# Re-interleaving the projection jobs with the S5, indexer-score and top-k generators: new job order, step rates and start/drain indices

A Trainium2 kernel in Tile, reviewed for correctness before it was run.

## The reference

~~~python
import math
import jax, jax.numpy as jnp
from jax import lax
import numpy as np
D_MODEL = 1024
BATCH = 1
SEQ = 1024
DEPTH = 1
CHUNK = 64
QBLK = 128
EPS = 1e-6
NEG = -1e30
SSM_WIDTH = D_MODEL
SSM_GROUP = 16
SSM_GROUPS = SSM_WIDTH // SSM_GROUP
SSM_STATE = 64
DT_MIN = 1e-3
DT_MAX = 1e-1
N_HEADS = 8
HEAD_DIM = 128
N_KV_HEADS = 2
Q_PER_KV = N_HEADS // N_KV_HEADS
ATT_WIDTH = N_HEADS * HEAD_DIM
KV_WIDTH = N_KV_HEADS * HEAD_DIM
IDX_HEADS = 16
IDX_DIM = 64
TOPK_MAX = 256
ROPE_THETA = 500000.0
ATT_ROT = HEAD_DIM // 4
IDX_ROT = IDX_DIM // 4
FFN_HIDDEN = -(-8 * D_MODEL // (3 * 256)) * 256
SPLIT_SIZES = (SSM_WIDTH, ATT_WIDTH, KV_WIDTH, KV_WIDTH, IDX_HEADS * IDX_DIM, IDX_DIM, IDX_HEADS, D_MODEL, D_MODEL)
IN_WIDTH = SSM_WIDTH + ATT_WIDTH + 2 * KV_WIDTH + IDX_HEADS * IDX_DIM + IDX_DIM + IDX_HEADS + 2 * D_MODEL
kernel_name = 'hybrid_s5_dsa_gated_block'
def _split_points():
    pts, acc = [], 0
    for s in SPLIT_SIZES[:-1]:
        acc += s
        pts.append(acc)
    return pts
def _rmsnorm(x, g):
    xf = x.astype(jnp.float32)
    y = xf * lax.rsqrt(jnp.mean(xf * xf, axis=-1, keepdims=True) + EPS)
    return (y * g.astype(jnp.float32)).astype(x.dtype)
def _rope_partial(x, pos, rot_dim):
    half = rot_dim // 2
    inv_freq = ROPE_THETA ** (-jnp.arange(half, dtype=jnp.float32) / half)
    ang = pos.astype(jnp.float32)[:, None] * inv_freq[None, :]
    cos = jnp.cos(ang)[:, None, :]
    sin = jnp.sin(ang)[:, None, :]
    xr = x[..., :rot_dim].astype(jnp.float32)
    x1, x2 = xr[..., :half], xr[..., half:]
    rot = jnp.concatenate([x1 * cos - x2 * sin, x1 * sin + x2 * cos], axis=-1).astype(x.dtype)
    return jnp.concatenate([rot, x[..., rot_dim:]], axis=-1)
def _s5_branch(u, a_re, a_im, log_dt, b_re, b_im, c_re, c_im, d_skip, w_glu):
    bsz, L, _ = u.shape
    f32 = jnp.float32
    uf = u.astype(f32).reshape(bsz, L, SSM_GROUPS, SSM_GROUP)
    dt = jnp.exp(log_dt.astype(f32))[:, None]
    ar = a_re.astype(f32)
    ai = a_im.astype(f32)
    mag = jnp.exp(ar * dt)
    lb_re = mag * jnp.cos(ai * dt)
    lb_im = mag * jnp.sin(ai * dt)
    num_re = lb_re - 1.0
    num_im = lb_im
    den = ar * ar + ai * ai
    f_re = (num_re * ar + num_im * ai) / den
    f_im = (num_im * ar - num_re * ai) / den
    bu_re = jnp.einsum('blgc,gpc->lbgp', uf, b_re.astype(f32))
    bu_im = jnp.einsum('blgc,gpc->lbgp', uf, b_im.astype(f32))
    x_re = f_re * bu_re - f_im * bu_im
    x_im = f_re * bu_im + f_im * bu_re
    shp = (L, 1, SSM_GROUPS, SSM_STATE)
    a_s_re = jnp.broadcast_to(lb_re, shp)
    a_s_im = jnp.broadcast_to(lb_im, shp)
    def combine(e1, e2):
        a1r, a1i, b1r, b1i = e1
        a2r, a2i, b2r, b2i = e2
        return (a2r * a1r - a2i * a1i,
                a2r * a1i + a2i * a1r,
                a2r * b1r - a2i * b1i + b2r,
                a2r * b1i + a2i * b1r + b2i)
    _, _, h_re, h_im = lax.associative_scan(combine, (a_s_re, a_s_im, x_re, x_im), axis=0)
    y = (jnp.einsum('lbgp,gcp->blgc', h_re, c_re.astype(f32))
         - jnp.einsum('lbgp,gcp->blgc', h_im, c_im.astype(f32))
         + d_skip.astype(f32) * uf)
    y = jax.nn.gelu(y.reshape(bsz, L, SSM_WIDTH))
    y = y * jax.nn.sigmoid(y @ w_glu.astype(f32))
    return y.astype(u.dtype)
def _dsa_branch(q, k, v, qi, ki, wi, pos):
    bsz, L, _ = q.shape
    f32 = jnp.float32
    k_sel = min(TOPK_MAX, L // 4)
    nblk = L // QBLK
    q = _rope_partial(q.reshape(bsz, L, N_HEADS, HEAD_DIM), pos, ATT_ROT)
    k = _rope_partial(k.reshape(bsz, L, N_KV_HEADS, HEAD_DIM), pos, ATT_ROT)
    v = v.reshape(bsz, L, N_KV_HEADS, HEAD_DIM)
    qi = _rope_partial(qi.reshape(bsz, L, IDX_HEADS, IDX_DIM), pos, IDX_ROT)
    ki = _rope_partial(ki.reshape(bsz, L, 1, IDX_DIM), pos, IDX_ROT)[:, :, 0].astype(f32)
    key_chunk = pos // CHUNK
    def to_blocks(a):
        return jnp.moveaxis(a.reshape((bsz, nblk, QBLK) + a.shape[2:]), 1, 0)
    def block_fn(args):
        qb, qib, wb, qpos = args
        rel = jnp.einsum('bqhd,bsd->bqhs', qib.astype(f32), ki) * (IDX_DIM ** -0.5)
        score = jnp.einsum('bqhs,bqh->bqs', jax.nn.relu(rel), wb.astype(f32) * (IDX_HEADS ** -0.5))
        allowed = key_chunk[None, :] <= (qpos // CHUNK)[:, None]
        score = jnp.where(allowed[None], score, NEG)
        top_val, top_idx = lax.top_k(score, k_sel)
        valid = top_val > 0.5 * NEG
        kg = jax.vmap(lambda kk, ii: kk[ii])(k, top_idx)
        vg = jax.vmap(lambda vv, ii: vv[ii])(v, top_idx)
        qg = qb.reshape(bsz, QBLK, N_KV_HEADS, Q_PER_KV, HEAD_DIM)
        s = jnp.einsum('bqgrd,bqkgd->bqgrk', qg, kg).astype(f32) * (HEAD_DIM ** -0.5)
        s = jnp.where(valid[:, :, None, None, :], s, NEG)
        p = jax.nn.softmax(s, axis=-1).astype(v.dtype)
        o = jnp.einsum('bqgrk,bqkgd->bqgrd', p, vg)
        return o.reshape(bsz, QBLK, ATT_WIDTH)
    out = lax.map(block_fn, (to_blocks(q), to_blocks(qi), to_blocks(wi), pos.reshape(nblk, QBLK)))
    return jnp.moveaxis(out, 0, 1).reshape(bsz, L, ATT_WIDTH)
def setup_inputs(seed: int = 0) -> dict:
    key = jax.random.key(seed)
    ks = jax.random.split(key, 19)
    f32 = jnp.float32
    G, P, C = SSM_GROUPS, SSM_STATE, SSM_GROUP
    def nrm(k, shape, scale):
        return jax.random.normal(k, shape, f32) * scale
    x = nrm(ks[0], (BATCH, SEQ, D_MODEL), 1.0)
    norm1_g = 1.0 + nrm(ks[1], (DEPTH, D_MODEL), 0.02)
    w_in = nrm(ks[2], (DEPTH, D_MODEL, IN_WIDTH), D_MODEL ** -0.5)
    a_re = -0.5 * jnp.exp(nrm(ks[3], (DEPTH, G, P), 0.02))
    a_im = math.pi * jnp.arange(P, dtype=f32) + nrm(ks[4], (DEPTH, G, P), 0.02)
    log_dt = jax.random.uniform(ks[5], (DEPTH, G), f32, math.log(DT_MIN), math.log(DT_MAX))
    b_re = nrm(ks[6], (DEPTH, G, P, C), (2 * C) ** -0.5)
    b_im = nrm(ks[7], (DEPTH, G, P, C), (2 * C) ** -0.5)
    c_re = nrm(ks[8], (DEPTH, G, C, P), P ** -0.5)
    c_im = nrm(ks[9], (DEPTH, G, C, P), P ** -0.5)
    d_skip = nrm(ks[10], (DEPTH, G, C), 1.0)
    w_glu = nrm(ks[11], (DEPTH, SSM_WIDTH, SSM_WIDTH), SSM_WIDTH ** -0.5)
    w_branch_a = nrm(ks[12], (DEPTH, SSM_WIDTH, D_MODEL), SSM_WIDTH ** -0.5)
    w_branch_b = nrm(ks[13], (DEPTH, ATT_WIDTH, D_MODEL), ATT_WIDTH ** -0.5)
    w_out = nrm(ks[14], (DEPTH, D_MODEL, D_MODEL), D_MODEL ** -0.5)
    norm2_g = 1.0 + nrm(ks[15], (DEPTH, D_MODEL), 0.02)
    w_ffn_in = nrm(ks[16], (DEPTH, D_MODEL, 2 * FFN_HIDDEN), D_MODEL ** -0.5)
    w_ffn_out = nrm(ks[17], (DEPTH, FFN_HIDDEN, D_MODEL), FFN_HIDDEN ** -0.5)
    norm_f_g = 1.0 + nrm(ks[18], (D_MODEL,), 0.02)
    return {'x': x, 'norm1_g': norm1_g, 'w_in': w_in, 'a_re': a_re, 'a_im': a_im, 'log_dt': log_dt,
            'b_re': b_re, 'b_im': b_im, 'c_re': c_re, 'c_im': c_im, 'd_skip': d_skip, 'w_glu': w_glu,
            'w_branch_a': w_branch_a, 'w_branch_b': w_branch_b, 'w_out': w_out, 'norm2_g': norm2_g,
            'w_ffn_in': w_ffn_in, 'w_ffn_out': w_ffn_out, 'norm_f_g': norm_f_g}
def reference(x, norm1_g, w_in, a_re, a_im, log_dt, b_re, b_im, c_re, c_im, d_skip, w_glu,
              w_branch_a, w_branch_b, w_out, norm2_g, w_ffn_in, w_ffn_out, norm_f_g):
    L = x.shape[1]
    pos = jnp.arange(L, dtype=jnp.int32)
    split_pts = _split_points()
    for i in range(DEPTH):
        h = _rmsnorm(x, norm1_g[i])
        proj = h @ w_in[i]
        u, q, k, v, qi, ki, wi, ga, gb = jnp.split(proj, split_pts, axis=-1)
        ya = _s5_branch(u, a_re[i], a_im[i], log_dt[i], b_re[i], b_im[i], c_re[i], c_im[i], d_skip[i], w_glu[i])
        yb = _dsa_branch(q, k, v, qi, ki, wi, pos)
        merged = jax.nn.sigmoid(ga) * (ya @ w_branch_a[i]) + jax.nn.sigmoid(gb) * (yb @ w_branch_b[i])
        x = x + merged @ w_out[i]
        h2 = _rmsnorm(x, norm2_g[i])
        g, up = jnp.split(h2 @ w_ffn_in[i], [FFN_HIDDEN], axis=-1)
        x = x + (jax.nn.silu(g) * up) @ w_ffn_out[i]
    return _rmsnorm(x, norm_f_g)
_drawn_inputs = setup_inputs
def setup_inputs(seed=0):
    import zlib
    import numpy as np
    out = dict(_drawn_inputs(seed))
    spreads = {}
    factors = {'norm1_g': 5.656,
     'a_re': 8.0,
     'a_im': 2.877,
     'log_dt': 2.972,
     'b_re': 4.045,
     'b_im': 4.095,
     'c_re': 4.086,
     'c_im': 4.062,
     'norm2_g': 3.934,
     'norm_f_g': 2.908}
    for name, (base, spread) in spreads.items():
        noise = np.random.default_rng([zlib.crc32(name.encode()), seed]).standard_normal(out[name].shape)
        drawn = base * np.exp(spread * noise) if base else spread * noise
        out[name] = __import__('jax').numpy.asarray(drawn.astype(out[name].dtype))
    for name, factor in factors.items():
        out[name] = (out[name] * factor).astype(out[name].dtype)
    return out
~~~

## The kernel before

This version passed the check below.

Parts that the change does not touch are left out, as marked.

~~~python
import math
from contextlib import ExitStack
import concourse.bass as bass
import concourse.tile as tile
from concourse import mybir
from concourse._compat import with_exitstack
F32 = mybir.dt.float32
F32R = mybir.dt.float32r
I32 = mybir.dt.int32
BF16 = mybir.dt.bfloat16
AF = mybir.ActivationFunctionType
OP = mybir.AluOpType
AX = mybir.AxisListType
PSUM = bass.MemoryType.PSUM
P = 128
D = 1024
L = 1024
KT = 8
EPS = 1e-6
NEG = -1e30
TOPK = 256
NA = 4
QSCALE = 1.0 / math.sqrt(128.0)
TINY = 2.0 ** -126
LIM = -4.9999996974480125e+29
FFN = 2816
FT = FFN // P
T_KI, T_V, T_U, T_Q, T_QI, T_GA, T_GB, T_GLU, T_BRA, T_BRB, T_OUT, T_FFN = (
    0, 3, 5, 13, 21, 29, 37, 45, 53, 61, 69, 77)
C2A, C2B = 0.0019352436065673828, 6.357301884918343e-08
I2PH, I2PL = 0.15911865234375, 3.629074853961356e-05
BRA0 = 28
SSV = 5
GPW = 4
YJ = 28
S5R = (2, 3, 3)
RAWT = None
LATE = (3, 2, 1, 0)
FP = (6, 7)
IDXR = (2, 3, 2, 2)
TK0 = 21
BRA1 = (2,)
BRB0 = 9
PGB = 4
BRB1 = 4
@with_exitstack
def block_kernel(ctx, tc, xT, gv, wk, wfo, rope, s5s, s5b, s5c, ldt, dsk, cst, cm, out):
    nc = tc.nc
    V, S, G, PE, SP = nc.vector, nc.scalar, nc.gpsimd, nc.tensor, nc.sync
    const = ctx.enter_context(tc.tile_pool(name="const", bufs=1))
    dram = ctx.enter_context(tc.tile_pool(name="dram", bufs=1, space=bass.MemoryType.DRAM))
    wp = ctx.enter_context(tc.tile_pool(name="wp", bufs=2))
    pg = ctx.enter_context(tc.tile_pool(name="pg", bufs=PGB, space=PSUM))
    px = ctx.enter_context(tc.tile_pool(name="px", bufs=8 - PGB, space=PSUM))
    gvt = const.tile([P, 3, KT], F32, name="gvt")
    S.dma_start(out=gvt, in_=gv)
    ones = const.tile([P, 1], F32, name="ones")
    V.memset(ones, 1.0)
    warm = const.tile([P, 1], F32, name="warm")
    S.activation(warm, ones, AF.Copy)
    ident = const.tile([P, P], F32, name="ident")
    S.dma_start(out=ident, in_=cst[0])
    def dm(eng, out, in_):
        eng.dma_start(out=out.bitcast(F32), in_=in_.bitcast(F32))
    def r32(ap):
        return ap.bitcast(F32)
    n_w, wx = [0], []
    def load_w(t, kt=KT, src=None, eng=None):
        raw = wp.tile([P, KT, P], F32, tag="raw", name="raw")
        SP.dma_start(out=raw[:, :kt], in_=wk[t] if src is None else src)
        pool = wx[0] if wx and n_w[0] % 3 == 2 else wp
        n_w[0] += 1
        hi = pool.tile([P, KT, P], F32R, tag="whi", name="whi")
        lo = pool.tile([P, KT, P], F32R, tag="wlo", name="wlo")
        (eng or S.copy)(hi[:, :kt], raw[:, :kt])
        V.tensor_tensor(lo[:, :kt], raw[:, :kt], r32(hi[:, :kt]), op=OP.subtract)
        return hi, lo
    POOLW = G.tensor_copy
    def rstd_bcast(pool, ss, dst, cols, keep=None, pool2=None):
        n = (cols.stop - cols.start) // P
        pp, tag = pool2 or (px, "x")
        sm = pp.tile([P, 512], F32, tag=tag, name="ssm")
        for j in range(n):
            PE.matmul(sm[:, j:j + 1], ss[:, cols.start + j * P:cols.start + (j + 1) * P], ones,
                      start=True, stop=True)
        v = pool.tile([P, 8], F32, tag="rs_v", name="rs_v")
        r = pool.tile([P, 8], F32, tag="rs_r", name="rs_r")
        t = pool.tile([P, 8], F32, tag="rs_t", name="rs_t")
        v, r, t = v[:, :n], r[:, :n], t[:, :n]
        V.tensor_scalar(v, sm[:, :n], 1.0 / D, EPS, op0=OP.mult, op1=OP.add)
        S.activation(t, v, AF.Sqrt)
        V.reciprocal(r, t)
        V.tensor_tensor(t, r, r, op=OP.mult)
        V.tensor_tensor(t, t, v, op=OP.mult)
        V.tensor_scalar(t, t, -0.5, 1.5, op0=OP.mult, op1=OP.add)
        V.tensor_tensor(r, r, t, op=OP.mult)
        if keep:
            for o, f in keep:
                V.tensor_scalar(o, r, f, None, op0=OP.mult)
        for j0 in range(0, n, 4):
            w = min(4, n - j0)
            bc = pp.tile([P, 512], F32, tag=tag, name="bc")
            for j in range(w):
                PE.matmul(bc[:, j * P:(j + 1) * P], r[:, j0 + j:j0 + j + 1].to_broadcast([P, P]), ident,
                          start=True, stop=True)
            S.copy(dst[:, cols.start + j0 * P:cols.start + (j0 + w) * P], bc[:, :w * P])
    H0, H1 = slice(0, 512), slice(512, 1024)
    ALL = slice(0, L)
    HALVES = [H0, H1]
    off = [0]
    for i in range(2, 8):
        off.append(off[-1] + P * (i + 1))
    mp = tc.alloc_tile_pool(name="mp", bufs=1)
    sc = mp.tile([P, off[-1]], F32, name="sc")
    seg = lambda i: sc[:, off[i - 2]:off[i - 1]]
    rqi = mp.tile([P, KT], F32, name="rqi")
    rq = mp.tile([P, KT], F32, name="rq")
    nrq = mp.tile([P, KT], F32, name="nrq")
    cmz = mp.tile([P, 256], F32, name="cmz")
    V.memset(cmz[:, :P], 0.0)
    S.dma_start(out=cmz[:, P:], in_=cm)
    hp = tc.alloc_tile_pool(name="hp", bufs=1)
    h_hi = hp.tile([P, KT, L], F32R, name="h_hi")
    h_lo = hp.tile([P, KT, L], F32R, name="h_lo")
    rb = hp.tile([P, L], F32, name="rb")
    def head(first_w):
        with tc.tile_pool(name="xp", bufs=1, side="right") as xp:
            ss = [xp.tile([P, L], F32, name=f"ss{j}") for j in range(2)]
            ws = []
            for k in range(KT):
                x = (xp.tile([P, L], F32, tag="x", name="x", bufs=4) if k < 4 else
                     ep.tile([P, L], F32, tag=("eh", "el")[k % 2], name="x"))
                SP.dma_start(out=x, in_=xT[k * P:(k + 1) * P])
                if k < len(first_w):
                    ws.append(load_w(first_w[k]))
                g = gvt[:, 0, k:k + 1]
                S.activation(h_hi[:, k], x, AF.Copy, scale=g)
                V.scalar_tensor_tensor(h_lo[:, k], x, g, r32(h_hi[:, k]), op0=OP.mult, op1=OP.subtract)
                if k == 0:
                    G.tensor_tensor(ss[0], x, x, op=OP.mult)
                elif k == SSV:
                    S.activation(ss[1], x, AF.Square)
                else:
                    S.activation(x, x, AF.Square)
                    e, j = (G, 0) if k < SSV else (V, 1)
                    e.tensor_tensor(ss[j], ss[j], x, op=OP.add)
            V.tensor_tensor(ss[0], ss[0], ss[1], op=OP.add)
            rstd_bcast(xp, ss[0], rb, slice(0, L), [(rqi, 0.125), (rq, QSCALE), (nrq, -QSCALE)])
        return ws
    kscr = dram.tile([2, 2, P, L], F32R, name="kscr")
    vscr = dram.tile([2, KT, P, 256], F32R, name="vscr")
    qscr = dram.tile([KT, P, 8, 2, P], F32R, name="qscr")
    qiscr = dram.tile([2, 64, 16, 768], F32R, name="qiscr")
    gscr = dram.tile([2, KT, P, L], F32, name="gscr")
    mascr = dram.tile([KT, P, L], F32, name="mascr")
    oscr = dram.tile([2, P, 8, 512], F32R, name="oscr")
    mscr = dram.tile([KT, P, 512], F32, name="mscr")
    x2scr = dram.tile([KT, P, L], F32, name="x2scr")
    hscr = dram.tile([FT, P, L], F32, name="hscr")
    uscr = [dram.tile([8, P, P], F32, name=f"uscr{b}") for b in range(8)]
    yscr = [dram.tile([P, 8, P], F32, name=f"yscr{b}") for b in range(8)]
    ep = tc.alloc_tile_pool(name="ep", bufs=2, side="right")
    tk = tc.alloc_tile_pool(name="tk", bufs=1, side="right")
    ip = tc.alloc_tile_pool(name="ip", bufs=1, side="right")
    ki1 = ip.tile([P, L], F32R, name="ki1")
    ki2 = ip.tile([P, L], F32R, name="ki2")
    wq = ip.tile([P, 6, 16], F32, name="wq")
    def split(hi, lo, src):
        S.copy(hi, src)
        V.tensor_tensor(lo, src, r32(hi), op=OP.subtract)
    def split_rb(hi, lo, ps, c):
        t = ep.tile([P, 512], F32, tag="et", name="et")[:, :c.stop - c.start]
        V.tensor_tensor(t, ps, rb[:, c], op=OP.mult)
        S.copy(hi, t)
        V.tensor_tensor(lo, t, r32(hi), op=OP.subtract)
        return t
    def gemm(ws, act, evac, chunks=HALVES, pool=None):
        hi, lo = ws
        for c in chunks:
            n = c.stop - c.start
            full = px.tile([P, 512], F32, tag="x", name="gx") if pool else pg.tile([P, 512], F32, tag="g", name="g")
            ps = full[:, :n]
            for k in range(KT):
                PE.matmul(ps, hi[:, k], act[0][:, k, c], start=(k == 0), stop=False)
# ... lines 185 to 190 left out
    H = (h_hi, h_lo)
    def hilo(width=L):
        hi = ep.tile([P, L], F32R, tag="eh", name="eh")
        lo = ep.tile([P, L], F32R, tag="el", name="el")
        return hi[:, :width], lo[:, :width]
    def table(tag, k, c):
        t = rp.tile([P, 512], F32, tag=tag, name=tag)[:, :c.stop - c.start]
        S.dma_start(out=t, in_=rope[k, :, c])
        return t
    def job_ki(ws):
        ra = rp.tile([P, L], F32, tag="t3", name="ra")
        def evac(c, ps):
# ... lines 203 to 205 left out
            xs = rp.tile([P, 512], F32, tag="t4", name="xs")
# ... lines 207 to 221 left out
    def job_kn(j, ws, pool=None):
        hi, lo = hilo()
        pw = px.tile([P, 512], F32, tag="x", name="pw") if j == 0 else None
# ... lines 225 to 239 left out
    def rope2(x1, x2, c, s):
        n = x1.shape[1]
        t1 = rp.tile([P, 512], F32, tag="t4", name="t1")[:, :n]
        t2 = rp.tile([P, 512], F32, tag="t5", name="t2")[:, :n]
# ... lines 244 to 249 left out
    QC = [slice(256, 640), slice(640, 1024)]
    def heads_job(base, b1, b2, tab, chunks, w, t0, put):
        def jobs(b):
            xt = rp.tile([P, L], F32, tag=("t2" if b == b1 else "t3"), name="xt")[:, :w]
# ... lines 254 to 278 left out
    def job_u(b):
        o = ep.tile([P, L], F32, tag="eh", name="uo")
# ... lines 281 to 285 left out
    def job_gate(w, m):
        o = ep.tile([P, L], F32, tag="eh", name="go")
# ... lines 288 to 290 left out
    def job_v(d):
        o = ep.tile([P, L], F32, tag="eh", name="vo")
        gemm(load_w(T_V + d), H, lambda c, ps: V.tensor_tensor(o[:, c], ps, rb[:, c], op=OP.mult))
        hi, lo = hilo()
        for c in range(2):
            pv = px.tile([P, 512], F32, tag="x", name="pv")
# ... lines 297 to 307 left out
    def job_idx(h):
        st = ip.tile([P, 768], F32R, tag="st", name="st", bufs=2)
        dm(SP, st, qiscr[:, :, h].rearrange("a d t -> (a d) t"))
        for i in range(2, 8):
            for c in pieces(i):
                n = c.stop - c.start
                ps = px.tile([P, 512], F32, tag="x", name="ips")[:, :n]
# ... lines 315 to 323 left out
    scp = tc.alloc_tile_pool(name="scp", bufs=1, side="right")
    GR = 64
    wr = scp.tile([P, GR, 9], F32, name="wr")
    wi = scp.tile([P, GR, 9], F32, name="wi")
    wfr = scp.tile([P, GR, 8], F32, name="wfr")
    wfs = scp.tile([P, GR, 8], F32, name="wfs")
    r8 = scp.tile([P, GR], F32, name="r8")
    qh = scp.tile([P, GR // 2], F32, name="qh")
    ql = scp.tile([P, GR // 2], F32, name="ql")
    cvec = scp.tile([P, P], F32, name="cvec")
    hpi = scp.tile([P, 1], F32, name="hpi")
    dk = scp.tile([16, GR], F32, name="dk")
    toep = [scp.tile([P, 4, P], F32, name=f"toep{j}") for j in range(2)]
    MAGIC = 12582912.0
    TWO_PI_S = 6.2831850
    def s5_consts():
        tp = sct
        n_t = [0]
        def T():
            n_t[0] += 1
            return tp.tile([P, GR], F32, name=f"c{n_t[0]}")
# ... lines 345 to 347 left out
        MU, AD, SU = OP.mult, OP.add, OP.subtract
        ai2 = tp.tile([P, 2, GR], F32, name="ai2")
# ... lines 350 to 361 left out
        def expm1_parts(x):
            n, r, q, e = T(), T(), T(), T()
            ei = tp.tile([P, GR], I32, name=f"ei{n_t[0]}")
# ... lines 365 to 416 left out
        u1 = tp.tile([P, GR, 4], F32, name="u1")
        u2 = tp.tile([P, GR, 4], F32, name="u2")
# ... lines 419 to 441 left out
        rh = tp.tile([P, GR], F32R, name="rh")
# ... lines 443 to 458 left out
    def s5_angles(b, sp):
        MU, AD, SU = OP.mult, OP.add, OP.subtract
        gt = G.tensor_tensor
        W = [P, 4, P]
        t1, t2 = [sp.tile(W, F32, tag=t, name=t) for t in ("t1", "t2")]
        t3 = sp.tile([P, 4, 9, 16], F32, tag="m2", name="t3").rearrange("p g s c -> p (g s c)")[:, :512]
# ... lines 465 to 475 left out
    def s5_half(b, hf, sp, U, ang):
        g0 = b * 8 + hf * 4
        gs = slice(g0, g0 + 4)
        MU, AD, SU = OP.mult, OP.add, OP.subtract
        gt = G.tensor_tensor
        W = [P, 4, P]
        def T(tag, bufs=1):
            return sp.tile(W, F32, tag=tag, name=tag, bufs=bufs)
        bco = lambda t, e0, n: t[:, gs, e0:e0 + n, None].to_broadcast([P, 4, n, 16])
        bb = sp.tile([P, 2, 4, 16], F32, tag="bb", name="bb")
        cc = sp.tile([P, 2, 4, 16], F32, tag="cc", name="cc")
# ... lines 487 to 490 left out
        m2 = sp.tile([P, 4, 9, 16], F32, tag="m2", name="m2")
        bt = sp.tile([P, 4, 8, 16], F32, tag="bt", name="bt")
# ... lines 493 to 495 left out
        ct1 = sp.tile([P, 4, 9, 16], F32, tag="ct1", name="ct1", bufs=2)
# ... lines 497 to 500 left out
        pt = px.tile(W, F32, tag="x", name="s5t")
# ... lines 502 to 504 left out
        pk = px.tile(W, F32, tag="x", name="s5k")
        for g in range(4):
            PE.matmul(pk[:16, g], bt[:, g, 7], ct1[:, g, 0:8], start=True, stop=True)
        kt = sp.tile([16, 4, P], F32, tag="kt", name="kt")
        dd = sp.tile([16, 4, 16], F32, tag="dd", name="dd")
# ... lines 510 to 523 left out
        pa = px.tile(W, F32, tag="x", name="s5a")
# ... lines 525 to 539 left out
        py = px.tile(W, F32, tag="x", name="s5y")
# ... lines 541 to 543 left out
        ys = sp.tile(W, F32, tag="ys", name="ys")
# ... lines 545 to 547 left out
    def s5_batch(b, sp):
        U = sp.tile([P, 8, P], F32, tag="U", name="U", bufs=1)
# ... lines 550 to 554 left out
    def topk():
        bits = tk.tile([P, 6], I32, name="bits")
        cand = tk.tile([P, 6], I32, name="cand")
        cnt = tk.tile([P, 6], F32, name="cnt")
        thr = tk.tile([P, 6], F32, name="thr")
        msk = tk.tile([P, 6], I32, name="msk")
        lim = tk.tile([P, 6], F32, name="lim")
        junk = tk.tile([P, L], BF16, name="junk")
        junk2 = tk.tile([P, L], BF16, name="junk2")
        zero = tk.tile([P, 1], F32, name="zero")
# ... lines 565 to 604 left out
        for i in range(7, 1, -1):
            n = P * (i + 1)
            x, t = seg(i), thr[:, i - 2:i - 1]
            eq = ep.tile([P, L], F32, tag="eh", name="eq")
            pre = ep.tile([P, L], F32, tag="el", name="pre")
# ... lines 610 to 618 left out
    def job_glu(m, ya):
        def evac(c, ps):
            sg = ep.tile([P, 512], F32, tag="et", name="sg")
            t = ep.tile([P, 512], F32, tag="et", name="yt")
# ... lines 623 to 627 left out
    def gate_in(w, m, c):
        t = ep.tile([P, L], F32, tag="eh", name="gate")[:, :c.stop - c.start]
# ... lines 630 to 641 left out
    def branch_a(ya):
        nxt = load_w(T_BRA, eng=POOLW)
        for m in range(8):
            ws, gt_ = nxt, gate_in(0, m, ALL)
            for c in HALVES:
                ps = pg.tile([P, 512], F32, tag="g", name="g")
# ... lines 648 to 652 left out
    def branch_b(ob, c, put):
        nxt = load_w(T_BRB)
        for m in range(8):
            ws, gt_ = nxt, gate_in(1, m, c)
            ma = ep.tile([P, L], F32, tag="el", name="ma")[:, :512]
# ... lines 658 to 660 left out
            ps = pg.tile([P, 512], F32, tag="g", name="g")
# ... lines 662 to 665 left out
    def scores(i, g, kk, at, pr):
        nk = P * (i + 1)
        q = at.tile([P, 4, 2, P], F32R, tag="q", name="q", bufs=2)
        dm(SP, q, qscr[i, :, 4 * g:4 * g + 4])
        mask = cmz[:, P * (1 - i):] if i < 2 else seg(i)
        mx = at.tile([P, 4, 4], F32, tag="mx", name="mx", bufs=2)
        for h in range(4):
            p = at.tile([P, L], F32, tag="p", name="p", bufs=8)
            pc = pieces(i)
            for n, c in enumerate(pc):
                ps = px.tile([P, 512], F32, tag="x", name="sps")[:, :c.stop - c.start]
# ... lines 677 to 683 left out
            V.tensor_scalar(mx[:, h, 2:3], mx[:, h, n - 1:n], nrq[:, i:i + 1], None, op0=OP.mult)
            S.activation(p[:, :nk], p[:, :nk], AF.Exp, bias=mx[:, h, 2:3], scale=rq[:, i:i + 1],
                         accum_out=mx[:, h, 3:4])
            V.reciprocal(mx[:, h, 3:4], mx[:, h, 3:4])
            if h % 2 or i < 4:
                V.tensor_scalar(p[:, :nk], p[:, :nk], mx[:, h, 3:4], None, op0=OP.mult)
            else:
                S.activation(p[:, :nk], p[:, :nk], AF.Copy, scale=mx[:, h, 3:4])
            pr.append(p)
            yield
    n_fl = [0]
    def weighted(i, g, vv, at, pr, ob):
        def flip(kb):
            pt = pg.tile([P, 512], F32, tag="g", name="pt")
            for h in range(4):
                PE.transpose(pt[:, h * P:(h + 1) * P], pr[h][:, kb * P:(kb + 1) * P], ident)
            n_fl[0] += 1
            th, tl = ([at.tile([P, 512], F32R, tag=t, name=t, bufs=2) for t in ("th", "tl")] if n_fl[0] % 3 else
                      [ep.tile([P, 512], F32R, tag="et", name=t) for t in ("th", "tl")])
            split(th, tl, pt)
            return th, tl
        fl = [flip(kb) for kb in range(min(2, i + 1))]
        po = pg.tile([P, 512], F32, tag="g", name="po")
        for kb in range(i + 1):
            if kb + 2 <= i:
                fl.append(flip(kb + 2))
            th, tl = fl.pop(0)
            PE.matmul(po, vv[g][0][:, kb], th, start=(kb == 0), stop=False)
            PE.matmul(po, vv[g][1][:, kb], th, start=False, stop=False)
            PE.matmul(po, vv[g][0][:, kb], tl, start=False, stop=(kb == i))
            yield
        ov = po.rearrange("p (h t) -> p h t", h=4)
        if ob is None:
            sb = ep.tile([P, L], F32R, tag="el", name="sb")
            sh, sl = sb[:, :512], sb[:, 512:]
            split(sh, sl, po)
            for part, t in ((0, sh), (1, sl)):
                dm(SP, oscr[part, :, 4 * g:4 * g + 4, (i - 4) * P:(i - 3) * P],
                   t.rearrange("p (h t) -> p h t", h=4))
        else:
            split(ob[0][:, 4 * g:4 * g + 4, i * P:(i + 1) * P], ob[1][:, 4 * g:4 * g + 4, i * P:(i + 1) * P], ov)
    def attention(units, kk, vv, at, ob):
        prs = [[] for _ in units]
        yield from scores(*units[0], kk, at, prs[0])
        for n, (i, g) in enumerate(units):
            nx = scores(*units[n + 1], kk, at, prs[n + 1]) if n + 1 < len(units) else iter(())
            done = 0
            for kb, _ in enumerate(weighted(i, g, vv, at, prs[n], ob)):
                while done < 4 * (kb + 1) / (i + 1):
                    next(nx, None)
                    done += 1
                yield
    def job_out(m, c, mg, xg, ss):
        xt = ep.tile([P, L], F32, tag="eh", name="xt")[:, :512]
        SP.dma_start(out=xt, in_=xT[m * P:(m + 1) * P, c])
        ps = pg.tile([P, 512], F32, tag="g", name="g")
        drain(ksteps(load_w(T_OUT + m), mg, slice(0, 512), ps))
        t = ep.tile([P, 512], F32, tag="et", name="nt")
        V.scalar_tensor_tensor(t, ps, 0.5, xt, op0=OP.mult, op1=OP.add)
        SP.dma_start(out=x2scr[m, :, c], in_=t)
        add_sq(t, ss[:, c], m == 0)
        S.activation(xg[:, m, c], t, AF.Copy, scale=gvt[:, 1, m:m + 1])
    def add_sq(x, ss, first, eng=None):
        if first:
            S.activation(ss, x, AF.Square)
        else:
            sq = ep.tile([P, L], F32, tag="el", name="sq")[:, :x.shape[1]]
            S.activation(sq, x, AF.Square)
            (eng or V).tensor_tensor(ss, ss, sq, op=OP.add)
    def hl(t, k, n=1):
        return t[:, k] if n == 1 else t[:, k:k + n].rearrange("p a b -> p (a b)")
    def ffn_pair(j, B, ft, sm, first, hook=None):
        ra, rw = [wp.tile([P, KT, P], F32, tag="raw", name="raw") if first or t == RAWT else
                  ft.tile([P, KT, P], F32, tag=t, name=t, bufs=2) for t in ("ra", "rw")]
        SP.dma_start(out=ra, in_=wk[T_FFN + j])
        SP.dma_start(out=rw, in_=wk[T_FFN + FT + j])
        a11, a12, a21, a22 = ra[:, :4], ra[:, 4:], rw[:, :4], rw[:, 4:]
        s1, s2, s3, s4 = [sm.tile([P, 4, P], F32, tag=f"s{q}", name=f"s{q}") for q in range(1, 5)]
        G.tensor_tensor(s1, a21, a22, op=OP.add)
        G.tensor_tensor(s2, s1, a11, op=OP.subtract)
        G.tensor_tensor(s3, a11, a21, op=OP.subtract)
        G.tensor_tensor(s4, a12, s2, op=OP.subtract)
        state = {"n": 0}
        def mul(a, b):
            n = state["n"]
            if n % 2 == 0:
                state["w"] = (wp.tile([P, KT, P], F32R, tag="whi", name="whi"),
                              wp.tile([P, KT, P], F32R, tag="wlo", name="wlo"))
            state["n"] += 1
            hi, lo = [t[:, 4 * (n % 2):4 * (n % 2) + 4] for t in state["w"]]
            split(hi, lo, a)
            ps = (px, pg)[n % 2].tile([P, 512], F32, tag="xg"[n % 2], name="pm")
            for k in range(4):
                PE.matmul(ps, hi[:, k], b[:, k], start=(k == 0), stop=False)
                PE.matmul(ps, hi[:, k], b[:, 4 + k], start=False, stop=False)
                PE.matmul(ps, lo[:, k], b[:, k], start=False, stop=(k == 3))
            return ps
        def T(tag):
            return ft.tile([P, 512], F32, tag=tag, name=tag, bufs=2)
        def add(o, a, b):
            V.tensor_tensor(o, a, b, op=OP.add)
            return o
        gate = ep.tile([P, L], F32, tag="eh", name="gate")
        hid = ep.tile([P, L], F32, tag="el", name="hid")
        m1 = T("m1")
        S.copy(m1, mul(a11, B["b11"]))
        u2 = add(T("u2"), mul(s2, B["t2"]), m1)
        u3 = add(T("u3"), mul(s3, B["t3"]), u2)
        m5 = mul(s1, B["t1"])
        u4 = add(T("u4"), m5, u2)
        add(hid[:, H1], m5, u3)
        add(gate[:, H1], mul(s4, B["b22"]), u4)
        if hook:
            hook()
        add(gate[:, H0], mul(a12, B["b21"]), m1)
        add(hid[:, H0], mul(a22, B["t4"]), u3)
        for c in (H1, H0):
            G.tensor_tensor(gate[:, c], gate[:, c], rb2[:, c], op=OP.mult)
            S.activation(gate[:, c], gate[:, c], AF.Silu)
            G.tensor_tensor(gate[:, c], gate[:, c], rb2[:, c], op=OP.mult)
            V.tensor_tensor(hid[:, c], hid[:, c], gate[:, c], op=OP.mult)
        SP.dma_start(out=hscr[j], in_=hid)
    def drain(it):
        for _ in it:
            pass
    w0, w1 = head([T_KI, T_KI + 1])
    sct = tc.alloc_tile_pool(name="sct", bufs=1, side="right")
    rp = tc.alloc_tile_pool(name="rp", bufs=1, side="right")
    job_ki(w0)
    job_kn(0, w1)
    job_kn(1, load_w(T_KI + 2), px)
    job_u(0)
    qi = heads_job(T_QI, 0, 4, 4, QC, 768, 256, put_qi)
    qq = heads_job(T_Q, 0, 1, 2, HALVES, L, 0, put_q)
    for j in qi[:2] + qq[:2]:
        j()
    rp.release()
    s5_consts()
    sct.release()
    wx.append(tc.alloc_tile_pool(name="wx", bufs=1, side="right"))
    sp = tc.alloc_tile_pool(name="sp", bufs=1, side="right")
    U_ = [lambda b=b: job_u(b) for b in range(8)]
    q_ = qq[2:]
    main = qi[2:6] + U_[1:2] + qi[6:] + U_[2:3] + q_[:2] + U_[3:4] + q_[2:4] + U_[4:5] + q_[4:]
    gates = [lambda w=w, m=m: job_gate(w, m) for w in range(2) for m in range(8)]
    vs = [lambda d=d: job_v(d) for d in range(2)]
    main += U_[5:6] + vs[:1] + gates[:2] + U_[6:7] + vs[1:] + gates[2:4] + U_[7:] + gates[4:]
    def chain(*gs):
        for g in gs:
            yield from g
    s5 = chain(*[s5_batch(b, sp) for b in range(8)])
    idx = chain(*[job_idx(h) for h in range(16)])
    tkg = topk()
    G.memset(sc, 0.0)
    for i in range(2, 8):
        G.tensor_tensor(seg(i)[:, i * P:], seg(i)[:, i * P:], cmz[:, P:], op=OP.add)
    def gelu_in():
        for b in range(8):
            yl = ep.tile([P, 8, P], F32, tag="eh", name="yl")
            yg = ep.tile([P, P, 8], F32, tag="el", name="yg")
            SP.dma_start(out=yl, in_=yscr[b].rearrange("(s co) g c -> (co g) s c", s=8))
            S.activation(yg.rearrange("p c s -> p s c"), yl, AF.Gelu_apprx_tanh)
            split(y_hi[:, b], y_lo[:, b], yg.rearrange("p c s -> p (c s)"))
            yield
    yp = None
    for j, f in enumerate(main):
        steps_ = [s5] * (S5R[j % len(S5R)] if j >= 2 else 0)
        steps_ += [idx] * (IDXR[j % len(IDXR)] if j >= 7 else 0)
        steps_ += [tkg] * (1 + j % 2 if j >= TK0 else 0)
        first, second = steps_[::2], steps_[1::2]
        between[:] = [lambda: [next(g, None) for g in first]]
        f()
        between.clear()
        for g in second:
            next(g, None)
        if j == YJ:
            drain(s5)
            drain(idx)
            sp.release()
            wx.pop().release()
            scp.release()
            ip.release()
            yp = tc.alloc_tile_pool(name="yp", bufs=1, side="right")
            y_hi = yp.tile([P, KT, L], F32R, name="y_hi")
            y_lo = yp.tile([P, KT, L], F32R, name="y_lo")
            gel = gelu_in()
        if j > YJ:
            next(gel, None)
    drain(gel)
    hp.release()
    yap = tc.alloc_tile_pool(name="yap", bufs=1)
    ya = (yap.tile([P, KT, L], F32R, name="ya_hi"), yap.tile([P, KT, L], F32R, name="ya_lo"))
    for m in range(8):
        job_glu(m, ya)
        next(tkg, None)
        next(tkg, None)
    drain(tkg)
    yp.release()
    tk.release()
    at = tc.alloc_tile_pool(name="at", bufs=1, side="right")
    for t_ in ("th", "tl"):
        at.tile([P, 512], F32R, tag=t_, name=t_, bufs=2)
    kk = [[at.tile([P, L], F32R, name=f"kk{g}{part}") for part in range(2)] for g in range(2)]
    vv = [[at.tile([P, KT, P], F32R, name=f"vv{g}{part}") for part in range(2)] for g in range(2)]
    bra = branch_a(ya)
    for _ in range(BRA0):
        next(bra, None)
    early = attention([(i, g) for i in (7, 6, 5, 4) for g in range(2)], kk, vv, at, None)
    def load_kv(g, t, scr):
        for part in range(2):
            dm(SP, t[g][part], scr(part))
    load_kv(0, kk, lambda part: kscr[part, 0])
    next(early)
    load_kv(0, vv, lambda part: vscr[part, :, :, :P].rearrange("k p d -> p k d"))
    load_kv(1, kk, lambda part: kscr[part, 1])
    load_kv(1, vv, lambda part: vscr[part, :, :, P:].rearrange("k p d -> p k d"))
    for n, _ in enumerate(early):
        for _ in range(BRA1[n % len(BRA1)]):
            next(bra, None)
    drain(bra)
    yap.release()
    op_ = tc.alloc_tile_pool(name="op", bufs=1)
    ob = (op_.tile([P, 8, L], F32R, name="o_hi"), op_.tile([P, 8, L], F32R, name="o_lo"))
    for h in range(0, 8, 4):
        for part in range(2):
            dm(SP, ob[part][:, h:h + 4, 512:], oscr[part, :, h:h + 4])
    brb = branch_b(ob, H1, lambda m, t: SP.dma_start(out=mscr[m], in_=t))
    for n, _ in enumerate(attention([(i, g) for i in LATE for g in range(2)], kk, vv, at, ob)):
        if n >= BRB0:
            for _ in range(BRB1):
                next(brb, None)
    drain(brb)
    at.release()
    mbp = tc.alloc_tile_pool(name="mbp", bufs=1, side="right")
    map_ = tc.alloc_tile_pool(name="map", bufs=1, side="right")
    def slot(key):
        return pools[key[:-1]].tile([P, KT, 512], F32R, tag="q" + key[-1], name=key)
    pools = {"mb": mbp, "ma": map_}
    mgB = (slot("mb0"), slot("mb1"))
    for m in range(8):
        t = ep.tile([P, 512], F32, tag="et", name="mt")
        SP.dma_start(out=t, in_=mscr[m])
        split(mgB[0][:, m], mgB[1][:, m], t)
    mgA = (slot("ma0"), slot("ma1"))
    drain(branch_b(ob, H0, lambda m, t: split(mgA[0][:, m], mgA[1][:, m], t)))
    op_.release()
    mp.release()
    xp2 = tc.alloc_tile_pool(name="xp2", bufs=1)
    ss = xp2.tile([P, L], F32, name="ss2")
    rb2 = xp2.tile([P, L], F32, name="rb2")
    cbp = pools["c"] = tc.alloc_tile_pool(name="cbp", bufs=1)
    sm = tc.alloc_tile_pool(name="sm", bufs=1)
    xgp = tc.alloc_tile_pool(name="xgp", bufs=1)
    xg = xgp.tile([P, KT, L], F32, name="xg")
    B = {"b22": slot("c0"), "t3": slot("c1"), "t2": slot("c2")}
    def put(key, k, x):
        split(B[key][:, k], B[key][:, 4 + k], x)
    for m in range(8):
        job_out(m, H1, mgB, xg, ss)
        if m >= 4:
            k = m - 4
            put("b22", k, xg[:, m, H1])
            G.tensor_tensor(xg[:, k, H0], xg[:, m, H1], xg[:, k, H1], op=OP.subtract)
            put("t3", k, xg[:, k, H0])
    rstd_bcast(ep, ss, rb2, H1)
    B["b11"], B["t1"] = slot("mb0"), slot("mb1")
    for k in range(4):
        job_out(k, H0, mgA, xg, ss)
        put("b11", k, xg[:, k, H0])
        G.tensor_tensor(xg[:, k, H1], xg[:, k, H1], xg[:, k, H0], op=OP.subtract)
        put("t1", k, xg[:, k, H1])
        G.tensor_tensor(xg[:, k, H1], xg[:, 4 + k, H1], xg[:, k, H1], op=OP.subtract)
        put("t2", k, xg[:, k, H1])
    for m in range(4, 8):
        job_out(m, H0, mgA, xg, ss)
    B["b21"], B["t4"] = slot("ma0"), slot("ma1")
    for k in range(4):
        x = xg[:, 4 + k, H0]
        put("b21", k, x)
        V.tensor_tensor(x, x, xg[:, k, H1], op=OP.subtract)
        put("t4", k, x)
    xgp.release()
    ft = tc.alloc_tile_pool(name="ft", bufs=1)
    for j in range(FT):
        ffn_pair(j, B, ft, sm, j == 0, None if j else lambda: rstd_bcast(ep, ss, rb2, H0))
    KP, HM = 5, (slice(0, 512), slice(512, 1024))
    K1, K2, KT0 = 0, 2 * KP, 4 * KP
    RS = [r32(slot(key)) for key in ("mb0", "c2", "c1", "mb1", "c0")]
    map_.release()
    mq = tc.alloc_tile_pool(name="mq", bufs=1, side="right")
    ss0 = mq.tile([P, KT, 512], F32, tag="s0", name="s0")
    ss1, raw3 = [mq.tile([P, 2, 512], F32, tag=t, name=t) for t in ("s1", "raw3")]
    bh3, bl3 = [mq.tile([P, 2, 512], F32R, name=t) for t in ("bh3", "bl3")]
    def unit(blk, kp):
        u = KP * blk + kp
        return RS[u // 4][:, 2 * (u % 4):2 * (u % 4) + 2]
    b11, b21, b12, b22 = [[unit(q, kp) for kp in range(KP)] for q in range(4)]
    sa = [ss0[:, 2 * kp:2 * kp + 2] if kp < 4 else ss1 for kp in range(KP)]
    queues = {"load": [], "dve": []}
    def paced(ins, queue):
        q = queues[queue]
        if q:
            tc.add_manual_dep(ins.ins, q[-1].ins.name,
                              mybir.DependencyInfo(mybir.DependencyClass.NoSync, mybir.DependencyReason.DATA),
                              reason="paced")
        q.append(ins)
    def load(out, in_):
        paced(SP.dma_start(out=out, in_=in_), "load")
    def hid_in(t, k0, kp, c):
        load(out=t[kp], in_=hscr[k0 + 2 * kp:k0 + 2 * kp + 2, :, c].rearrange("k p t -> p k t"))
    def w_in(t, k0, kp, mh):
        load(out=t, in_=wfo[k0 + 2 * kp:k0 + 2 * kp + 2, :, HM[mh]].rearrange("k p d -> p k d"))
# ... lines 996 to 998 left out
    def raw_w(k0, kp, mh):
        t = (raw3 if n_raw[0] % 3 == 2 else
             two(wp.tile([P, KT, P], F32, tag="raw", name="raw")))
# ... lines 1002 to 1004 left out
    def rings():
# ... lines 1006 to 1008 left out
        a = [two(pool.tile([P, KT, P], F32R, tag=t, name=t)) for t in ("whi", "wlo")]
        if n < 2:
            b = [two(ft.tile([P, KT, P], F32R, tag=t, name=t, bufs=2)) for t in ("ra", "rw")]
        elif n % 3 == 1:
            b = [bh3, bl3]
        else:
            b = [ep.tile([P, L], F32R, tag=t, name=t).rearrange("p (a b) -> p a b", a=2) for t in ("eh", "el")]
# ... lines 1016 to 1018 left out
    AD, SU = OP.add, OP.subtract
# ... lines 1020 to 1048 left out
    def bank(x):
        return [(px if x else pg).tile([P, 512], F32, tag="gx"[x], name="pm") for _ in range(4)]
# ... lines 1051 to 1061 left out
    ORDER = (2, 1, 5, 6, 3, 7, 4)
# ... lines 1063 to 1091 left out
    def tail_in(q):
        if q == 0:
            tact.append(slot("c0"))
            twt.append(mq.tile([P, KT, 512], F32R, tag="s0", name="tw"))
        raw = (wp.tile([P, KT, P], F32, tag="raw", name="raw") if q % 2 else
               mq.tile([P, 2, 512], F32, tag="s1", name="traw")).rearrange("p a b -> p (a b)")
# ... lines 1098 to 1101 left out
    def fout(c, m):
        ps = pg.tile([P, 512], F32, tag="g", name="g")[:, :c.stop - c.start]
# ... lines 1104 to 1126 left out
    HB = (slice(0, 256), slice(256, 512))
# ... lines 1128 to 1137 left out
    xr = tc.alloc_tile_pool(name="xr", bufs=1)
    x2 += [xr.tile([P, L], F32, name=f"x2_{m}") for m in range(8)]
    wz.append(tc.alloc_tile_pool(name="wz", bufs=1))
    for t_ in ("whi", "wlo"):
        wz[0].tile([P, KT, P], F32R, tag=t_, name=t_)
    X1 = bank(1)
    Y = None
    pend = []
    for n, (p, kp) in enumerate(steps):
        if kp == 0:
            if p in (2, 5):
                Y = bank(0)
# ... lines 1150 to 1184 left out
_COLS = {"u": 0, "q": 1024, "k": 2048, "v": 2304, "qi": 2560, "ki": 3584, "wi": 3648, "ga": 3664, "gb": 4688}
def lay_out(inputs):
# ... lines 1187 to 1190 left out
    C = _COLS
# ... lines 1192 to 1200 left out
    cols += [C["q"] + h * 128 + d for d in range(128) for h in range(8)]
    cols += [C["qi"] + h * 64 + d for d in ki_order for h in range(16)]
    cols += list(range(C["ga"], C["ga"] + 1024)) + list(range(C["gb"], C["gb"] + 1024))
    pu = np.array(perm_u)
# ... lines 1205 to 1241 left out
def kernel(**inputs):
# ... lines 1243 to 1247 left out
    aps = [nc.dram_tensor("in_" + n, v.shape, mybir.dt.from_np(v.dtype), kind="ExternalInput").ap()
           for n, v in arrays.items()]
    o = nc.dram_tensor("out_yT", (D, L), F32, kind="ExternalOutput").ap()
# ... lines 1251 to 1255 left out
~~~

## The change

The change rebalances the main projection phase. The `job_u` projections move earlier among the q and qi blocks, so the S5 branch can run at a steady three steps per job and be drained at job 26 instead of 28. The indexer generator gets a flat two steps per job, and the top-k generator starts at job 23 with two steps per job. The arithmetic of each job is untouched; only the order of issue changes.

~~~diff
--- before.py
+++ after.py
@@ -31,15 +31,15 @@
 I2PH, I2PL = 0.15911865234375, 3.629074853961356e-05
 BRA0 = 28
 SSV = 5
 GPW = 4
-YJ = 28
-S5R = (2, 3, 3)
+YJ = 26
+S5R = (3,)
 RAWT = None
 LATE = (3, 2, 1, 0)
 FP = (6, 7)
-IDXR = (2, 3, 2, 2)
-TK0 = 21
+IDXR = (2,)
+TK0 = 23
 BRA1 = (2,)
 BRB0 = 9
 PGB = 4
 BRB1 = 4
@@ -823,12 +823,13 @@
     wx.append(tc.alloc_tile_pool(name="wx", bufs=1, side="right"))
     sp = tc.alloc_tile_pool(name="sp", bufs=1, side="right")
     U_ = [lambda b=b: job_u(b) for b in range(8)]
     q_ = qq[2:]
-    main = qi[2:6] + U_[1:2] + qi[6:] + U_[2:3] + q_[:2] + U_[3:4] + q_[2:4] + U_[4:5] + q_[4:]
+    main = qi[2:6] + U_[1:2] + qi[6:7] + U_[2:3] + qi[7:] + q_[:1] + U_[3:4] + q_[1:3] + U_[4:5] + q_[3:4] + U_[5:6]
+    main += q_[4:]
     gates = [lambda w=w, m=m: job_gate(w, m) for w in range(2) for m in range(8)]
     vs = [lambda d=d: job_v(d) for d in range(2)]
-    main += U_[5:6] + vs[:1] + gates[:2] + U_[6:7] + vs[1:] + gates[2:4] + U_[7:] + gates[4:]
+    main += U_[6:7] + vs[:1] + gates[:1] + U_[7:] + vs[1:] + gates[1:]
     def chain(*gs):
         for g in gs:
             yield from g
     s5 = chain(*[s5_batch(b, sp) for b in range(8)])
@@ -848,9 +849,9 @@
     yp = None
     for j, f in enumerate(main):
         steps_ = [s5] * (S5R[j % len(S5R)] if j >= 2 else 0)
         steps_ += [idx] * (IDXR[j % len(IDXR)] if j >= 7 else 0)
-        steps_ += [tkg] * (1 + j % 2 if j >= TK0 else 0)
+        steps_ += [tkg] * (2 if j >= TK0 else 0)
         first, second = steps_[::2], steps_[1::2]
         between[:] = [lambda: [next(g, None) for g in first]]
         f()
         between.clear()
~~~

## The check

The check is the build for the chip, then a run in the instruction-level simulator with its race detector on. The run must end, and the outputs must be finite and agree with the reference within bounds. The ways it can end:

A. it passes
B. a data race: two accesses to the same memory (SBUF, PSUM or DRAM) that nothing orders, a PSUM bank conflict among them
C. a semaphore race: a wait that different increments can meet, or an increment or clear that is not ordered with a wait and can change what the wait sees
D. deadlock or hang: instructions wait on each other for ever, whether the build finds the cycle, the simulator stops, or the run times out
E. NaN or inf turns up in an output or on the way
F. wrong values: finite, but they differ from the reference by more than the check allows
G. a read of memory that was never written or still holds another tile's data, or an access out of bounds
H. the build refuses the kernel: no space, an operand or instruction that the hardware rules do not allow, or a check of the builder such as low-precision accumulation
I. the chip stops the program with an error

## The review, before the run

Only issue order changes, so each generator step must still be emitted after the job that produces its data. Dependencies are tracked in program order. A read emitted before its producer gets no edge to that producer; only the later write waits, as a WAR.

**Job indices after the change.**
- `qi[2:6]` is 0–3, U1 is 4, `qi[6:7]` is 5, U2 is 6 and `qi[7:]` is 7.
- `q_[:1]` is 8, U3 is 9, `q_[1:3]` is 10–11, U4 is 12, `q_[3:4]` is 13, U5 is 14 and `q_[4:]` is 15–16.
- U6 is 17, v0 is 18, one gate is 19, U7 is 20, v1 is 21 and the other gates are 22–36.
- There are 37 jobs, as before, and none is lost or duplicated.

**S5 against `job_u`.** The old rates emit 72 steps over j=2..28, which suggests nine steps per batch. Batch b then starts at step 9b+1. Steps emitted before each U is finished, counting two S5 steps in `first`:

| U | steps emitted | batch's first step |
|---|---|---|
| U1 | 8 | 10 |
| U2 | 14 | 19 |
| U3 | 23 | 28 |
| U4 | 32 | 37 |
| U5 | 38 | 46 |
| U6 | 47 | 55 |
| U7 | 56 | 64 |

All are safe. Three steps over j=2..26 give 75, so S5 is done before the drain at `YJ`.

**Top-k against idx.** The old schedule issues 33 idx `next` calls before the first top-k step at j=21. The new one issues 32 over j=7..22, and a 33rd in `first` at j=23 ahead of the top-k entry. The margin is the same.

**Release at `YJ = 26`.** `drain(s5)` and `drain(idx)` precede the `sp`, `wx`, `scp` and `ip` releases. Ten later jobs step `gel`, which needs eight, and `drain(gel)` follows. `tk` stays live until `drain(tkg)`. Safe.

**PSUM and slots.** Tags, buffer counts and tile shapes are unchanged. The order `s5, s5, idx` in `first` already occurred. No new cycle over slots appears.

**idx against the qi projections.** This is the place that deserves the least trust. `job_idx(h)` begins with `dm(SP, st, qiscr[:, :, h].rearrange("a d t -> (a d) t"))`, which loads all 64 dimensions of one head. The weight layout is `for d in ki_order for h in range(16)`, so each 128-column block holds 8 dimensions of all 16 heads. Every head therefore needs all eight qi blocks in `qiscr`.

In the old list the last qi job was j=6, and `[idx] * (... if j >= 7 ...)` began exactly after it. The new list puts `qi[7:]` at j=7, with U2 at j=6, while the threshold stays at 7.

At j=7, `steps_` is `[s5, s5, s5, idx, idx]`, so `first = steps_[::2]` is `[s5, s5, idx]`. That list is handed to `between`, which runs inside `f()`. The hook's call site is in omitted lines, but its name and the `second` loop after `f()` indicate that it fires between the gemm's column chunks. At that moment the second chunk of the last qi block has not been computed, so its store to `qiscr` cannot have been emitted in full.

The first `next(idx)` therefore emits the load of head 0 while 8 of its 64 dimensions, in both the hi and lo parts, lack at least part of their columns. That is up to 16 of the 128 partitions of `st`. `qiscr` is a `bufs=1` DRAM tile with no initial fill, so those bytes were never written. The later store is ordered behind the load, so this is not a race; the load simply comes too early.

The simulator supplies NaN for such bytes. On a chip such bytes would feed the contraction for head 0 and then `sc`. Head 1 is loaded at j=8 and would be sound. Only a hook that never fires for qi jobs would rescue this, since the `second` idx step comes after the store. The report may name the unwritten read or the NaN it yields.

Chances: A 9%, B 3%, C 1%, D 3%, E 28%, F 5%, G 49%, H 2%, I 0%.

Forecast: G

## The result

The version produced NaN or inf.

~~~text
NonfiniteError: qiscr_96 has 12288 nan elements, 12.5%
~~~

## Why

**The fault.** The new job list and the unchanged indexer threshold no longer agree:

- `main = qi[2:6] + U_[1:2] + qi[6:7] + U_[2:3] + qi[7:] + q_[:1] + ...`
- `steps_ += [idx] * (IDXR[j % len(IDXR)] if j >= 7 else 0)`

In the old list `qi[6:]` filled j=5 and j=6, so the last qi projection was done when indexer steps began at j=7. In the new list U2 takes j=6, and the last qi projection is itself job 7.

**Order of events.** At j=7 `steps_` is `[s5, s5, s5, idx, idx]`, so `first = steps_[::2]` is `[s5, s5, idx]`. This list goes into `between`, which is set before `f()` and cleared after it. The first `next(idx)` enters `job_idx(0)`, which begins with `dm(SP, st, qiscr[:, :, h].rearrange("a d t -> (a d) t"))`. That load is traced before the store of the block that job 7 is still producing. Dependencies follow program order, so the load gets no edge to that store; the store can only be ordered behind the load.

**The arithmetic.** `qiscr` is `[2, 64, 16, 768]`, so one head's slice has 2 · 64 · 768 = 98,304 elements. The message reports 12,288 NaN, 12.5 % of exactly that slice. The layout `for d in ki_order for h in range(16)` puts 8 dimensions of all 16 heads into each 128-column block. One missing block costs 2 · 8 · 768 = 12,288 elements per head. So all columns of one block were missing, in both the hi and the lo part.

**Repair.** None is shown. A small one, not run, restores the old prefix: `qi[2:6] + U_[1:2] + qi[6:] + U_[2:3] + q_[:1] + ...`. The last qi job is then j=6 and U2 is j=7. This would cure the order rather than silence a check, and it leaves every indexer and top-k count as it is.

U2 at j=7 stays safe for S5. Fifteen steps precede j=7 and two more run in `first`, 17 in all. In the passing version 59 S5 steps were issued before its U7 job at j=24. With equal batches and one hook call per job, each therefore has at least nine steps, and batch 2 starts at step 19 or later.

Raising the threshold to `j >= 8` would also remove this read. It would leave 31 indexer steps ahead of the first top-k step instead of 33, and whether 31 suffice is not settled.

**Unrelated lines.** `YJ`, `S5R`, `TK0`, the top-k rate and the gate and v order play no part. `IDXR` does not either: it gave two steps at j=7 before and after.

**Not settled.** The call site of `between` is left out; the count shows only that no part of the block's store was traced before the load. The message does not name the head; head 0 is counted from the code. Nothing shown runs the later schedule, including the top-k start and the drain at 26.

## On a chip

Yes: the load of head 0 is placed before the store of 8 of its 64 dimensions, so a chip would take whatever bytes that DRAM scratch held and feed them into the indexer scores, which can then choose the wrong keys. This rests on the code's order of issue; what the DRAM would hold, and so whether the result is NaN, wrong or right by chance, is not shown.

## The review in hindsight

The review named the cause: the last qi job at j=7, the threshold left at 7, the indexer step inside `between`, and 8 of 64 dimensions missing in both parts. Its "up to 16 of the 128 partitions" is the reported 12.5 %.

It chose another letter. The sentence "The report may name the unwritten read or the NaN it yields" holds; what went wrong is the weighing of the two, 49 % on G and 28 % on E.

An earlier sentence of its own, "The simulator supplies NaN for such bytes", pointed to E. `qiscr` is allocated once with `bufs=1` and no earlier tile owned its bytes, so nothing in the code leads to a refused read of another tile's data. What the message shows is never-written bytes read as NaN, a non-finite value in the slice being loaded.

"At least part of their columns" was cautious for lack of the hook's call site, and the count shows that all columns were missing. The remark that the indexer and top-k margin "is the same" is not tested by this run.

## What to carry to other kernels

When jobs are reordered, look for every hard-coded index threshold that stood for "the producers are finished" and recompute the last producer's index against it. Count steps issued from inside a job as earlier than that job's own store. A scratch-tensor load traced before its store gets no dependency on that store, so the scheduler does not repair the order. The NaN count divided by the slice size shows how much of the slice is missing, which can narrow down the producer.
